# A change to a kernel

A Trainium2 kernel in Tile. Each change is traced through the code before it is run; then its result is given, and at the end why.

## The inputs

From the reference program:

~~~python
D_MODEL = 1024
BATCH = 1
SEQ = 1024
DEPTH = 1
MIX_WIDTH = D_MODEL
SB_HEADS = 8
SB_HEAD_DIM = 64
SB_WIDTH = SB_HEADS * SB_HEAD_DIM
SB_SCALE = SB_HEAD_DIM ** -0.5
MLA_HEADS = 4
QK_NOPE = 128
QK_ROPE = 64
V_DIM = 128
Q_LORA = 256
KV_LORA = 128
MLA_WIDTH = MLA_HEADS * V_DIM
MLA_SCALE = (QK_NOPE + QK_ROPE) ** -0.5
ROPE_BASE = 10000.0
IN_COLS = 3 * SB_WIDTH + Q_LORA + KV_LORA + QK_ROPE
D_FF = 4 * D_MODEL
BLOCK_Q = 128
NORM_EPS = 1e-6
_first_inputs = first_inputs
_narrow_inputs = first_inputs
DEPTH_2 = 2
BLOCK = 128
HEAD_DIM = 64
N_HEADS_FOX = 16
N_HEADS_DIL = 16
WIDTH_FOX = N_HEADS_FOX * HEAD_DIM
WIDTH_DIL = N_HEADS_DIL * HEAD_DIM
DIL_PATTERNS = ((128, 1), (512, 4), (2048, 16))
N_HEADS_RET = 4
RET_QK_DIM = 256
RET_V_DIM = 512
RET_CHUNK = 128
ROT_BASE = 10000.0
EPS = 1e-6
NEG = -1e30
N_EVEN = (DEPTH_2 + 1) // 2
N_ODD = DEPTH_2 // 2
EVEN_IN = 4 * WIDTH_FOX + N_HEADS_FOX + 4 * WIDTH_DIL
EVEN_MIX = WIDTH_FOX + WIDTH_DIL
f32 = jnp.float32
def setup_inputs(seed=0):
    out = dict(first_inputs(seed))
    for name, value in second_inputs(seed + 1).items():
        if name != "x":
            out[name + "_2"] = value
    return out
def setup_inputs(seed=0):
    import zlib
    import numpy as np
    out = dict(_drawn_inputs(seed))
    spreads = {}
    factors = {'even_norm_2': 8.0, 'even_b_f_2': 3.947, 'odd_norm_2': 64.0, 'final_norm_2': 7.38}
    for name, (base, spread) in spreads.items():
        noise = np.random.default_rng([zlib.crc32(name.encode()), seed]).standard_normal(out[name].shape)
        drawn = base * np.exp(spread * noise) if base else spread * noise
        out[name] = __import__('jax').numpy.asarray(drawn.astype(out[name].dtype))
    for name, factor in factors.items():
        out[name] = (out[name] * factor).astype(out[name].dtype)
    return out
~~~

## The kernel

This version passes the check below. Parts that the changes do not touch are left out, as marked.

~~~python
import itertools
from contextlib import ExitStack
import numpy as np
import concourse.bass as bass
import concourse.tile as tile
from concourse import mybir
F32 = mybir.dt.float32
F32R = mybir.dt.float32r
I32 = mybir.dt.int32
AF = mybir.ActivationFunctionType
ALU = mybir.AluOpType
PSUM = bass.MemoryType.PSUM
DRAM = bass.MemoryType.DRAM
P = 128
S = 1024
D = 1024
KD = D // P
NQ = S // P
HALF = 512
EPS = 1e-6
NEG = -1e30
MAGIC = 12582912.0
MLA_SCALE = 192.0 ** -0.5
def _pieces(w):
    return [(0, w)] if w <= HALF else [(0, w // 2), (w // 2, w // 2)]
CFG = dict(a_ps=(2,2,2,2), c_ps=(2,3,2,1), c_spread="ddsssttodd", seq1='s0 a0 q1 s1 q2 v1 w0 s2 c0 c1 c2 c3 q3', seq2='p s3 m0', seq3='m1 g2 m2 g3 m3', sb_abs=(0, 1, 2, 3, 4, 5, 6, 7), whi='act', oy='l', a_w=6, b_w=9, c_w=6, d_w=7, o_w=6, a_sq='vp', a_spread='ddsstttdd', vfirst=0, hp=2000, hpe=2000, c_pp=0, c_pt=3, c_vp=9, c_hp=2, a_pp=0, a_pt=2, a_st=2, a_sp=2, a_hp=2, a_f=1, a_hl=1, c_st=2, c_sp=2, d_sp=2, d_stp=1, d_sa=1, d_kt=1, w=7, c_y=('uh7','ul7'), a_R=1, a_ang='angle', a_msq='', d_late=1, d_fin=((0,4),(4,6),(6,8)), d_sc="vvvvvvpp", d_out="ddssttoo", d_at=0, d_order3=(2,3,0,1),d_il=0, d_first=0, d_order=(2,3,0,1), d_ps=(2,2,2,2))
def _run(*steps):
    steps = list(steps)
    while steps:
        for s in list(steps):
            if next(s, steps) is steps:
                steps.remove(s)
class _Tags:
    def __init__(self, pool, rest=None, **tags):
        self.pool, self.rest, self.tags = pool, rest, {k: itertools.cycle(v) for k, v in tags.items()}
    def tile(self, shape, dt, tag, name):
        if tag in self.tags:
            return self.pool.tile(shape, dt, tag=next(self.tags[tag]), name=name)
        return self.rest.tile(shape, dt, tag=tag, name=name)
class _Net:
    def __init__(self, tc, ins, out):
        self.tc, self.nc, self.i, self.out = tc, tc.nc, ins, out
        self.n = 0
        self.banks = []
        self.whi = "act"
    def name(self, s):
        self.n += 1
        return f"{s}_{self.n}"
    def pool(self, ctx, bufs=1, **k):
        return ctx.enter_context(self.tc.tile_pool(name=self.name("pool"), bufs=bufs, reuse_waits="tile", **k))
    def t(self, pool, tag, shape=(P, S), dt=F32, name=None):
        return pool.tile(list(shape), dt, tag=tag, name=self.name(name or tag))
    def load(self, out, in_):
        self.nc.sync.dma_start(out=out, in_=in_)
    def psum(self, ctx, d, s=0, t=0, o=0):
        mk = lambda n: self.pool(ctx, n, space=PSUM) if n else None
        self.dps, self.sps, self.tps, self.ops = mk(d), mk(s), mk(t), mk(o)
        self.banks = []
    def spread(self, names):
        self.banks = [{"s": self.sps, "t": self.tps, "o": self.ops, "d": self.dps}[c] for c in names]
    def bank(self):
        pool = self.banks.pop(0) if self.banks else self.dps
        return self.t(pool, "b", (P, HALF), name="dense")
    def weights(self, ctx, n=6):
        self.wp = self.pool(ctx, n)
    def weight(self, src, nk, m, hi_eng=None, lo_eng="pool"):
        st = self.t(self.wp, "w", (P, nk * m), name="wst")
        self.load(st, src)
        hi, lo = [self.t(self.wp, "w", (P, nk * m), F32R, name=n) for n in ("whi", "wlo")]
        self.split(hi, lo, st, hi_eng or self.whi, lo_eng)
        return [x.rearrange("p (k m) -> p k m", k=nk) for x in (hi, lo)]
    def split(self, hi, lo, src, hi_eng="act", lo_eng="dve"):
        nc = self.nc
        if hi_eng == "act":
            nc.scalar.activation(out=hi, in_=src, func=AF.Copy)
        else:
            nc.vector.tensor_copy(out=hi, in_=src)
        if lo_eng == "pool":
            nc.gpsimd.tensor_tensor(out=lo, in0=src, in1=hi.bitcast(F32), op=ALU.subtract)
        else:
            nc.vector.tensor_tensor(out=lo, in0=src, in1=hi.bitcast(F32), op=ALU.subtract)
    def padd(self, out, a, b, op=ALU.add):
        self.nc.gpsimd.tensor_tensor(out=out, in0=a, in1=b, op=op)
    def add(self, eng, out, a, b, op=ALU.add):
        (self.nc.vector if eng == "v" else self.nc.gpsimd).tensor_tensor(out=out, in0=a, in1=b, op=op)
    def flip(self, out, src):
        self.nc.tensor.transpose(out, src, self.ident)
    def mm3(self, ps, ah, al, bh, bl):
        nc, n = self.nc, len(ah)
        for k in range(n):
            nc.tensor.matmul(out=ps, lhsT=ah[k], rhs=bh[k], start=k == 0, stop=False)
            nc.tensor.matmul(out=ps, lhsT=ah[k], rhs=bl[k], start=False, stop=False)
            nc.tensor.matmul(out=ps, lhsT=al[k], rhs=bh[k], start=False, stop=k == n - 1)
    def project(self, src, u, evac, m=P, halves=range(2), **kw):
        uh, ul = u
        nk = len(uh)
        wh, wl = src if isinstance(src, list) else self.weight(src, nk, m, **kw)
        for h in halves:
            ps = self.bank()
            sl = slice(h * HALF, (h + 1) * HALF)
            self.mm3(ps[:m], [wh[:, k, :] for k in range(nk)], [wl[:, k, :] for k in range(nk)],
                     [uh[k][:, sl] for k in range(nk)], [ul[k][:, sl] for k in range(nk)])
            with self.tc.high_priority(offset=CFG['hpe']):
                evac(ps[:m], sl)
    def weight_t(self, src, nk, ncol, **kw):
        kk, w = min(nk, 1024 // ncol), []
        for k0 in range(0, nk, kk):
            wh, wl = self.weight(src[:, k0 * ncol:(k0 + kk) * ncol], kk, ncol, **kw)
            w += [(wh[:, k, :], wl[:, k, :]) for k in range(kk)]
        return w
    def project_t(self, *a, **kw):
        _run(self.project_t_steps(*a, **kw))
    def project_t_steps(self, src, u, evac, ncol=256, **kw):
        uh, ul = u
        nk = len(uh)
        w = src if isinstance(src, list) else self.weight_t(src, nk, ncol, **kw)
        per = HALF // ncol
        for t0 in range(0, NQ, per):
            bank = self.bank()
            for t in range(t0, t0 + per):
                ps = bank[:, (t - t0) * ncol:(t - t0 + 1) * ncol]
                ts = slice(t * P, (t + 1) * P)
                self.mm3(ps, [a[:, ts] for a in uh], [a[:, ts] for a in ul], [a for a, _ in w], [b for _, b in w])
            with self.tc.high_priority(offset=CFG['hpe']):
                for t in range(t0, t0 + per):
                    evac(t, bank[:, (t - t0) * ncol:(t - t0 + 1) * ncol])
            yield
    def values(self, src, u, rcol, dst, dv=64, **kw):
        nc = self.nc
        def evac(t, ps):
            pv = ps.rearrange("p (h d) -> p h d", d=dv)
            hi, lo = dst(t)
            if rcol is None:
                nc.scalar.activation(out=hi, in_=pv, func=AF.Copy)
                nc.vector.tensor_tensor(out=lo, in0=pv, in1=hi.bitcast(F32), op=ALU.subtract)
            else:
                r = rcol[:, t:t + 1]
                nc.scalar.activation(out=hi, in_=pv, func=AF.Copy, scale=r)
                nc.vector.scalar_tensor_tensor(out=lo, in0=pv, scalar=r, in1=hi.bitcast(F32),
                                               op0=ALU.mult, op1=ALU.subtract)
        self.project_t(src, u, evac, **kw)
    def scaled_split(self, src, g, uh, ul):
        nc = self.nc
        nc.scalar.activation(out=uh, in_=src, func=AF.Copy, scale=g)
        nc.vector.scalar_tensor_tensor(out=ul, in0=src, scalar=g, in1=uh.bitcast(F32),
                                       op0=ALU.mult, op1=ALU.subtract)
    def sumsq(self, src, acc, first, tmp, g=1.0, engs="pp"):
        nc = self.nc
        if first:
            nc.scalar.activation(out=acc, in_=src, func=AF.Square, scale=g)
        else:
            for h in range(2):
                sl = slice(h * HALF, (h + 1) * HALF)
                sq = self.t(tmp, "sq", (P, HALF))
                nc.scalar.activation(out=sq, in_=src[:, sl], func=AF.Square, scale=g)
                self.add(engs[h], acc[:, sl], acc[:, sl], sq)
    def rstd(self, out, x, n, t0, t1):
        nc = self.nc
        nc.vector.tensor_scalar(out=t0, in0=x, scalar1=1.0 / n, scalar2=EPS, op0=ALU.mult, op1=ALU.add)
        nc.scalar.activation(out=t1, in_=t0, func=AF.Ln)
        nc.scalar.activation(out=out, in_=t1, func=AF.Exp, scale=-0.5)
        nc.vector.tensor_tensor(out=t1, in0=out, in1=out, op=ALU.mult)
        nc.vector.tensor_tensor(out=t1, in0=t1, in1=t0, op=ALU.mult)
        nc.vector.tensor_scalar(out=t1, in0=t1, scalar1=-0.5, scalar2=1.5, op0=ALU.mult, op1=ALU.add)
        nc.vector.tensor_tensor(out=out, in0=out, in1=t1, op=ALU.mult)
    def rstd_col(self, accs, n, r, ts=range(NQ), scale=None):
        ps = self.bank()
        for t in ts:
            for j, a in enumerate(accs):
                self.nc.tensor.matmul(out=ps[:, t:t + 1], lhsT=a[:, t * P:(t + 1) * P], rhs=self.ones,
                                      start=j == 0, stop=j == len(accs) - 1)
        sl = slice(ts[0], ts[-1] + 1)
        x = ps[:, sl]
        if scale is not None:
            y = self.t(self.cols, "rc2", (P, NQ))[:, sl]
            self.nc.vector.tensor_tensor(out=y, in0=scale[:, sl], in1=scale[:, sl], op=ALU.mult)
            self.nc.vector.tensor_tensor(out=y, in0=x, in1=y, op=ALU.mult)
            x = y
        self.rstd(r[:, sl], x, n, self.t(self.cols, "rc0", (P, NQ))[:, sl], self.t(self.cols, "rc1", (P, NQ))[:, sl])
    def rows(self, r, R, ts=range(NQ)):
        for t0 in range(ts[0], ts[-1] + 1, 4):
            ps, n = self.bank(), min(4, ts[-1] + 1 - t0)
            for t in range(n):
                self.nc.tensor.matmul(out=ps[:, t * P:(t + 1) * P], lhsT=r[:, t0 + t:t0 + t + 1].to_broadcast([P, P]),
                                      rhs=self.ident, start=True, stop=True)
            self.nc.scalar.activation(out=R[:, t0 * P:(t0 + n) * P], in_=ps[:, 0:n * P], func=AF.Copy)
    def stack(self, dst, a, b, sl=slice(0, S)):
        self.load(dst[0:64, sl].bitcast(F32), a)
        self.load(dst[64:128, sl].bitcast(F32), b)
    def scores(self, qb, terms):
        w = S - qb * P
        for off, pw in _pieces(w):
            ps = self.t(self.sps, "b", (P, HALF), name="score")
            for j, (q, k) in enumerate(terms):
                self.nc.tensor.matmul(out=ps[:, 0:pw], lhsT=q[:, qb * P:(qb + 1) * P],
                                      rhs=k[:, qb * P + off:qb * P + off + pw],
                                      start=j == 0, stop=j == len(terms) - 1)
            yield off, pw, ps[:, 0:pw]
    def prob(self, qb):
        if self.ptag:
            return self.t(self.pp, f"p{qb}", (P, S - qb * P), name="p")
        return self.t(self.pp, "p")
# ... lines 203 to 208 left out
        for j, (off, pw, ps) in enumerate(self.scores(qb, terms)):
# ... lines 210 to 220 left out
    def sticks(self, qb, terms, mask):
# ... lines 222 to 225 left out
        for off, pw, ps in self.scores(qb, terms):
# ... lines 227 to 238 left out
        return z
    def mix(self, qp, ps, vterms):
        nc = self.nc
        o = self.t(self.ops, "b", (P, HALF), name="mixed")[:, 0:2 * P]
# ... lines 243 to 269 left out
    def head64(self, terms, mask, probs, vt, hv, od, a):
        nc = self.nc
        for qp in range(NQ // 2):
            ps = [probs(2 * qp + i, terms, mask) for i in range(2)]
            vterms = lambda kb: [(vt[kb][:, hv].rearrange("p a d -> p (a d)"), x) for x in "hl"]
            o = self.mix(qp, ps, vterms)
            d = od[64 * a:64 * a + 64, 2 * qp * P:(2 * qp + 2) * P]
            nc.scalar.activation(out=d, in_=o[0:64], func=AF.Copy)
            nc.vector.tensor_tensor(out=d, in0=d, in1=o[64:128], op=ALU.add)
            yield
    def consts(self, ctx):
        nc, tc, I = self.nc, self.tc, self.i
# ... lines 282 to 298 left out
        dr = ctx.enter_context(tc.tile_pool(name="dram", bufs=1, space=DRAM))
        d = lambda n, s=(P, S): dr.tile(list(s), F32, name=n)
        self.o_dr = [d(f"o_dr{j}") for j in range(8)]
        self.x_dr = [d(f"x_dr{j}") for j in range(8)]
        self.y_dr = [d(f"y_dr{j}") for j in range(16)]
# ... lines 304 to 311 left out
    def rope_angles(self, ak, dst):
        nc, I = self.nc, self.i
        a, k = ak[:, 0:HALF], ak[:, HALF:S]
        for h in range(2):
# ... lines 316 to 320 left out
            for j, shift in ((5, 0.0), (4, 0.25)):
# ... lines 322 to 332 left out
                self.load(self.c_dr[j][:, sl], dst)
    def u_tiles(self, pool, n=KD):
        return ([self.t(pool, f"uh{j}", dt=F32R) for j in range(n)], [self.t(pool, f"ul{j}", dt=F32R) for j in range(n)])
    def first_mix(self, life, hstack):
        nc, tc, I = self.nc, self.tc, self.i
        acc_sb, acc_m = [self.t(self.pool(hstack, side="right"), n) for n in ("acc_sb", "acc_m")]
        with ExitStack() as c1:
# ... lines 340 to 349 left out
            self.zp, hp, vp, tmp = rp(), rp(CFG['a_hp']), rp(8), rp()
            new_vt = lambda: [self.t(vp, "v", (P, 4, 2, 64), F32R) for _ in range(NQ)]
            with ExitStack() as c2:
                u = self.u_tiles(self.pool(c2))
                acc = [acc_sb, acc_m]
                xs = []
                for k in range(KD):
                    x = self.t(hp, ("q1", "q2", "k1", "k1")[k // 2]) if k < 6 else self.t(self.pp, f"p{k - 6}")
                    xs.append(x)
                w = self.weight_t(I["w_vs"][0], KD, 256, hi_eng="dve") if CFG["vfirst"] else I["w_vs"][0]
                wqk = None if CFG["vfirst"] else [self.weight(I[n][0], KD, P, hi_eng="dve") for n in ("w_qs", "w_ks")]
                for k in range(KD):
                    self.load(xs[k], I["xT"][k])
                for k in range(KD):
                    self.scaled_split(xs[k], self.g["attn"][k], u[0][k], u[1][k])
                for k in range(KD):
                    self.sumsq(xs[k], acc[k % 2], k < 2, _Tags(self.pp, sq=("p2", "p3")), engs=CFG["a_sq"])
                self.load(mask, I["smask"])
                self.spread("ooo" + CFG["a_spread"])
                self.rstd_col(acc, D, r1)
                self.rows(r1, R1)
                vt = new_vt()
                if CFG["vfirst"]:
                    self.values(w, u, r1, lambda t: (vt[t][:, :, 0, :], vt[t][:, :, 1, :]))
                self.sb_qk(0, u, R1, tmp, wqk)
                if not CFG["vfirst"]:
                    self.values(w, u, r1, lambda t: (vt[t][:, :, 0, :], vt[t][:, :, 1, :]))
                def todo(what, i):
                    nonlocal vt
# ... lines 379 to 390 left out
                    elif what == "a":
                        self.rope_angles(acc_m, self.t(tmp, CFG["a_ang"], (P, HALF)))
                for x in CFG["seq1"].split():
                    todo(x[0], int(x[1]))
            m = None
            for x in CFG["seq2"].split():
                if x[0] == "b":
                    _run(self.sb_pair(int(x[1]), hp, vt, mask, tmp, acc_sb), self.mla_head(int(x[2]), m, acc_m))
                elif x[0] == "s":
                    _run(self.sb_pair(int(x[1]), hp, vt, mask, tmp, acc_sb))
                elif x == "p":
                    m = self.mla_prep(c1)
                else:
                    _run(self.mla_head(int(x[1]), m, acc_m))
            r_sb, r_m = [self.t(self.cols, n, (P, NQ)) for n in ("r_sb", "r_m")]
            self.rstd_col([acc_sb], 512, r_sb)
            self.rows(r_sb, acc_sb)
            sb.close()
            h = self.residual(hstack)
            with ExitStack() as c2:
                yp, ytmp = self.pool(c2, 4, side="right"), _Tags(row, self.pool(c2, side="right"), y=("R1", "smask"))
                g = self.out_group(0, I["w_o"], self.o_dr, h, yp, ytmp, gain=self.g["mix"], scale=acc_sb,
                                   init=lambda m: self.load(h[m], I["xT"][m]))
                for x in CFG["seq3"].split():
                    if x == "p":
                        m = self.mla_prep(c1)
                    elif x[0] == "g":
                        _run(itertools.islice(g, int(x[1])))
                    else:
                        _run(self.mla_head(int(x[1]), m, acc_m))
                _run(g)
            self.rstd_col([acc_m], 512, r_m)
            self.rows(r_m, acc_m)
        self.next_pools(life)
        self.whi = "act"
        self.open_norm()
        self.out_proj(range(1, 2), I["w_o"], self.o_dr, h, lambda m: self.next_norm(h, m, "mlp"), self.g["mix"], acc_m, ups=[None], side="left" if CFG["oy"] == "l" else "right")
        return h
    def residual(self, hstack):
        p = self.pool(hstack, side="right")
        return [self.t(p, f"h{j}") for j in range(KD)]
    def next_pools(self, life):
        self.life = life
        self.rows_pool = self.pool(life)
        self.weights(life, CFG["w"])
        self.next_u()
    def next_u(self):
        self.up0 = getattr(self, "up", None)
        self.up = self.pool(self.life)
    def open_norm(self):
        self.nas = ExitStack()
        self.na = self.pool(self.nas, side="right")
        self.nsq = self.pool(self.nas, 2, side="right")
    def next_norm(self, h, k, g, extra=None):
        nc = self.nc
        if k == 0:
            self.un, self.R, self.r = self.u_tiles(self.up), self.t(self.rows_pool, "R"), self.t(self.rows_pool, "r", (P, NQ))
            self.acc = self.t(self.na, "acc0")
            if extra:
                self.acc2 = self.t(self.na, "acc1")
        self.scaled_split(h[k], self.g[g][k], self.un[0][k], self.un[1][k])
        for i in range(2):
            sl = slice(i * HALF, (i + 1) * HALF)
            sq = self.t(self.nsq, "sq", (P, HALF)) if k else self.acc[:, sl]
            nc.scalar.activation(out=sq, in_=h[k][:, sl], func=AF.Square)
            if extra and k:
                nc.vector.scalar_tensor_tensor(out=self.acc2[:, sl], in0=sq, scalar=self.g[extra][k], in1=self.acc2[:, sl],
                                               op0=ALU.mult, op1=ALU.add)
            elif extra:
                nc.vector.tensor_scalar(out=self.acc2[:, sl], in0=sq, scalar1=self.g[extra][k], scalar2=None, op0=ALU.mult)
            if k:
                self.add("p" if extra else "vp"[i], self.acc[:, sl], self.acc[:, sl], sq)
    def sb_qk(self, pr, u, R, tmp, ws=None):
        nc, I = self.nc, self.i
        for w, isq in zip(ws or (I["w_qs"][pr], I["w_ks"][pr]), (True, False)):
            def evac(ps, sl, isq=isq):
                f = self.t(tmp, "f", (P, HALF))
                hl = self.t(tmp, "hl", (P, 2, HALF), F32R)
                if isq:
                    nc.vector.scalar_tensor_tensor(out=f, in0=ps, scalar=0.125, in1=R[:, sl], op0=ALU.mult, op1=ALU.mult)
                else:
                    nc.vector.tensor_tensor(out=f, in0=ps, in1=R[:, sl], op=ALU.mult)
                self.split(hl[:, 0, :], hl[:, 1, :], f, "act", "pool")
                self.load(self.qk_dr[pr][0 if isq else 1][:, :, sl], hl.bitcast(F32))
            self.project(w, u, evac)
    def sb_pair(self, pr, hp, vt, mask, tmp, acc):
        od = self.t(tmp, "od")
        qd, kd = self.qk_dr[pr]
        for a in range(2):
            q1, q2, k1 = [self.t(hp, n, dt=F32R) for n in ("q1", "q2", "k1")]
            rows = slice(64 * a, 64 * a + 64)
            self.stack(k1, kd[rows, 0, :], kd[rows, 1, :])
            self.stack(q1, qd[rows, 0, :], qd[rows, 0, :])
            self.stack(q2, qd[rows, 1, :], qd[rows, 1, :])
            yield from self.head64([(q1, k1), (q2, k1)], mask, self.sticks, vt, (2 * pr + a) % 4, od, a)
        self.sumsq(od, acc, pr == 0, tmp)
        self.load(self.o_dr[pr], od)
    def values_out(self, src, u, r1, tmp):
        hold = {}
        def dst(t):
            hold[0] = self.t(tmp, "hl", (P, 4, 2, 64), F32R)
            return hold[0][:, :, 0, :], hold[0][:, :, 1, :]
        nc = self.nc
        def evac(t, ps):
            pv = ps.rearrange("p (h d) -> p h d", d=64)
            hi, lo = dst(t)
            nc.scalar.activation(out=hi, in_=pv, func=AF.Copy, scale=r1[:, t:t + 1])
            nc.vector.scalar_tensor_tensor(out=lo, in0=pv, scalar=r1[:, t:t + 1], in1=hi.bitcast(F32),
                                           op0=ALU.mult, op1=ALU.subtract)
            self.load(self.v_dr[t], hold[0].rearrange("p a b c -> p (a b c)").bitcast(F32))
        self.project_t(src, u, evac)
    def mla_c(self, j, u, R1, tmp):
        nc = self.nc
        def evac(ps, sl):
            f = self.t(tmp, "f", (P, HALF))
            nc.vector.tensor_tensor(out=f, in0=ps, in1=R1[:, sl], op=ALU.mult)
            self.load(self.c_dr[j][:, sl], f)
        self.project(self.i["w_c"][j], u, evac)
    def mla_prep(self, ctx):
        nc, I = self.nc, self.i
# ... lines 511 to 515 left out
        with ExitStack() as c2:
            tmp = self.pool(c2)
            for names, gs, (hi, lo), n, scale in (((0, 1), self.g["q_a"], q, 256, MLA_SCALE), ((2,), self.g["kv_a"], c, 128, 1.0)):
                cf = [self.t(tmp, f"cf{j}") for j in names]
                R = self.t(tmp, f"R{n if CFG["a_R"] else 0}")
# ... lines 521 to 524 left out
                self.rstd_col([R], n, rc)
                if scale != 1.0:
                    nc.vector.tensor_scalar(out=rc, in0=rc, scalar1=scale, scalar2=None, op0=ALU.mult)
                self.rows(rc, R)
                for j, f in enumerate(cf):
# ... lines 530 to 532 left out
            C, N = cs[:, 0, :], cs[:, 1, :]
            self.load(C, self.c_dr[4])
            self.load(N, self.c_dr[5])
            last = nc.scalar.activation(out=cs, in_=cs, func=AF.Sin)
            with self.tc.issue_after(last.ins):
                nc.scalar.preload_act_table_set("natural_log_exp_and_others")
            f = self.t(tmp, "cf2")
# ... lines 540 to 551 left out
            for j in range(2):
                def evac(ps, sl, j=j):
                    nc.scalar.activation(out=xf[j][:, sl], in_=ps, func=AF.Copy)
                self.project(I["w_qb"][4 + j], q, evac)
            for h in range(2):
                sl = slice(h * HALF, (h + 1) * HALF)
                for j in range(2):
# ... lines 559 to 562 left out
                    self.padd(a, a, b, ALU.add if j else ALU.subtract)
                    self.split(hl[:, 0, :], hl[:, 1, :], a, "act", "pool")
                    for k in range(2):
                        self.load(self.rq_dr[2 * j + k][:, sl], hl[:, k, :].bitcast(F32))
        return dict(q=q, c=c, rope_k=rope_k, mask=mask, hp=self.pool(ctx), vp=self.pool(ctx), tmp=None if CFG["a_msq"] else self.pool(ctx))
    def mla_head(self, hd, m, acc_m):
        nc, I = self.nc, self.i
        hp, vp = m["hp"], m["vp"]
        qn, kn, qr = [[self.t(hp, n + str(j), dt=F32R) for j in range(2)] for n in ("qn", "kn", "qr")]
        for j in range(2):
            for part in range(2):
                for r in range(2):
                    self.load(qr[j][r * 64 + 32 * part:r * 64 + 32 * part + 32].bitcast(F32),
                              self.rq_dr[2 * part + j][32 * hd:32 * hd + 32])
        for dst, w, uu in ((qn, I["w_qb"][hd], m["q"]), (kn, I["w_kb"][hd], m["c"])):
            self.project(w, uu, lambda ps, sl, dst=dst: self.split(dst[0][:, sl], dst[1][:, sl], ps))
        vt = [self.t(vp, f"v{t}", (P, 2, P), F32R) for t in range(NQ)]
        self.values(I["w_vb"][hd], m["c"], None, lambda t: (vt[t][:, 0:1, :], vt[t][:, 1:2, :]), P, ncol=P)
        terms = [(qn[0], kn[0]), (qn[0], kn[1]), (qn[1], kn[0]), (qr[0], m["rope_k"]), (qr[1], m["rope_k"])]
        od = self.t(vp, "odm")
        for qp in range(NQ // 2):
            ps = [self.softmax(2 * qp + i, terms, m["mask"]) for i in range(2)]
            o = self.mix(qp, ps, lambda kb: [(vt[kb][:, 0, :], "h"), (vt[kb][:, 0, :], "l"), (vt[kb][:, 1, :], "h")])
            nc.scalar.activation(out=od[:, 2 * qp * P:(2 * qp + 2) * P], in_=o, func=AF.Copy)
            yield
        self.sumsq(od, acc_m, hd == 0, _Tags(self.pp, sq=(CFG["a_msq"],)) if CFG["a_msq"] else m["tmp"], engs="vp")
        self.load(self.o_dr[4 + hd], od)
    def out_group(self, gr, w, y_dr, hs, yp, tmp, after=None, gain=None, scale=None, init=None):
        nc = self.nc
        yh, yl = [], []
        for k in range(4 * gr, 4 * gr + 4):
            y = self.t(tmp, "y")
            self.load(y, y_dr[k])
            a, b = self.t(yp, "yh", dt=F32R), self.t(yp, "yl", dt=F32R)
            if gain:
                self.scaled_split(y, gain[k], a, b)
            else:
                self.split(a, b, y)
            yh.append(a)
            yl.append(b)
        for m in range(KD):
            g = init(m) if init else None
            def evac(ps, sl, m=m, g=g):
                if g is not None:
                    nc.vector.scalar_tensor_tensor(out=hs[m][:, sl], in0=hs[m][:, sl], scalar=g, in1=ps,
                                                   op0=ALU.mult, op1=ALU.add)
                elif scale is not None:
                    t = self.t(tmp, "ys", (P, HALF))
                    nc.vector.tensor_tensor(out=t, in0=ps, in1=scale[:, sl], op=ALU.mult)
                    self.add("v" if sl.start else "p", hs[m][:, sl], hs[m][:, sl], t)
                else:
                    nc.vector.tensor_tensor(out=hs[m][:, sl], in0=ps, in1=hs[m][:, sl], op=ALU.add)
            self.project(w[gr, m], (yh, yl), evac)
            if after:
                after(m)
            yield
    def out_proj(self, groups, w, y_dr, hs, after, gain=None, scale=None, ups=(), side="right", stage=None):
        with ExitStack() as ctx:
            self.psum(ctx, 8)
            tmp, yp = stage or self.pool(ctx, 2), None if all(ups) else self.pool(ctx, 4, side=side)
            for gr, up in zip(groups, itertools.cycle(ups)):
                _run(self.out_group(gr, w, y_dr, hs, self.next_y(up) if up else yp, tmp,
                                    after if gr == groups[-1] else None, gain, scale))
    def mlp(self, hs):
        nc, tc, I = self.nc, self.tc, self.i
        u, R = self.un, self.R
        with ExitStack() as ctx:
            self.psum(ctx, 8)
            tmp, hp = self.pool(ctx, 2), self.pool(ctx, 5)
            self.rstd_col([self.acc], D, self.r)
            self.rows(self.r, R)
            for b in range(8):
                hid = [], []
                for j in range(4):
                    a, l = self.t(hp, "hh", dt=F32R), self.t(hp, "hl", dt=F32R)
                    def evac(ps, sl, a=a, l=l):
                        t = self.t(tmp, "mt", (P, HALF))
                        nc.vector.scalar_tensor_tensor(out=t, in0=ps, scalar=0.0, in1=R[:, sl], op0=ALU.max, op1=ALU.mult)
                        nc.scalar.activation(out=t, in_=t, func=AF.Square)
                        self.split(a[:, sl], l[:, sl], t, "act", "pool")
                    self.project(I["w_up"][4 * b + j], u, evac, hi_eng="dve")
                    hid[0].append(a)
                    hid[1].append(l)
                for m in range(KD):
                    def evac(ps, sl, m=m):
                        nc.vector.tensor_tensor(out=hs[m][:, sl], in0=ps, in1=hs[m][:, sl], op=ALU.add)
                    self.project(I["w_dn"][b, m], hid, evac, hi_eng="dve")
                    if b == 7:
                        self.load(self.x_dr[m], hs[m])
                        self.next_norm(hs, m, "fe", "final^2")
    def even_scale(self, R1):
        r1 = self.t(self.cols, "r1", (P, NQ))
        self.rstd_col([self.acc], D, r1)
        self.rstd_col([self.acc2], D, self.r, scale=r1)
        self.nc.vector.tensor_tensor(out=self.r, in0=self.r, in1=r1, op=ALU.mult)
        self.rows(self.r, self.R)
        self.rows(r1, R1)
        self.load(self.r_dr, R1)
    def even(self, hstack):
        nc, tc, I = self.nc, self.tc, self.i
        with ExitStack() as ctx:
            self.psum(ctx, *CFG["c_ps"])
            u, R, r = self.un, self.R, self.r
            row = self.pool(ctx)
            mask = self.t(row, "mask")
            w_fa = self.weight(I["w_fa"][0], KD, 16)
            self.spread(CFG["c_spread"])
            self.even_scale(mask)
            self.nas.close()
            hstack.close()
            mask = self.t(row, "mask")
            self.load(mask, I["cmask"])
            vp = self.pool(ctx, CFG['c_vp'])
            with tc.tile_pool(name=self.name("fr"), bufs=1, reuse_waits="tile") as fp:
                self.forget_rows(w_fa, u, R, fp)
            self.ptag = CFG['c_pp'] == 0
            self.pp, self.ptp = self.pool(ctx, CFG['c_pp'] or 1), self.pool(ctx, CFG['c_pt'])
            hp, tmp, odp = self.pool(ctx, CFG['c_hp']), self.pool(ctx), self.pool(ctx, 2)
            vts, stage = {}, {}
            def dense(p):
                f, pr = "fd"[p // 8], p % 8
                stage[p] = []
                for w, isq in ((I["w_q" + f][pr], True), (I["w_k" + f][pr], False)):
                    x = self.t(tmp, "qf" if isq else "kf")
                    def evac(ps, sl, isq=isq, x=x):
                        if isq:
                            nc.vector.scalar_tensor_tensor(out=x[:, sl], in0=ps, scalar=0.125, in1=R[:, sl],
                                                           op0=ALU.mult, op1=ALU.mult)
                        else:
                            nc.vector.tensor_tensor(out=x[:, sl], in0=ps, in1=R[:, sl], op=ALU.mult)
                    self.project(w, u, evac)
                    stage[p].append(x)
                if p % 2 == 0:
                    vt = vts[p // 2] = [self.t(vp, "v", (P, 4, 2, 64), F32R) for _ in range(NQ)]
                    self.values(I["w_v" + f][pr // 2], u, r, lambda t: (vt[t][:, :, 0, :], vt[t][:, :, 1, :]))
            def gate(p, od):
                g = self.t(tmp, "gate")
                def evac(ps, sl):
                    s = self.t(tmp, "sg", (P, HALF))
                    nc.vector.tensor_tensor(out=g[:, sl], in0=ps, in1=R[:, sl], op=ALU.mult)
                    self.sigmoid(s, g[:, sl])
                    self.padd(g[:, sl], g[:, sl], s, ALU.mult)
                self.project(I["w_g" + "fd"[p // 8]][p % 8], u, evac)
                self.padd(od, od, g, ALU.mult)
                self.load(self.y_dr[p], od)
            def attend(p, mask):
                fox, pr = p < 8, p % 8
                q1, q2, k1 = [[self.t(hp, n, dt=F32R) for _ in range(2)] for n in ("q1", "q2", "k1")]
                k2 = [self.t(hp, "k2", dt=F32R) for _ in range(2)] if fox else None
                for x, isq in zip(stage.pop(p), (True, False)):
                    for h in range(2):
                        sl = slice(h * HALF, (h + 1) * HALF)
                        hl = self.t(tmp, "hl", (P, 2, HALF), F32R)
                        self.split(hl[:, 0, :], hl[:, 1, :], x[:, sl], "act", "pool")
                        for a in range(2):
                            rows = slice(64 * a, 64 * a + 64)
# ... lines 719 to 738 left out
            for p in range(16):
# ... lines 740 to 745 left out
                gate(p, od)
            hs, yp = self.next_res(self.up)
            R1 = self.t(odp, "od")
            self.load(R1, self.r_dr)
            def init(m):
                self.load(hs[m], self.x_dr[m])
                self.add("p", hs[m], hs[m], R1, ALU.mult)
                return self.g["final"][m]
            _run(self.out_group(0, I["w_eo"], self.y_dr, hs, yp, _Tags(tmp, y=("qf", "kf")), init=init))
        return hs
    def next_res(self, up):
        return [self.t(up, f"u{p}{j}") for p in "hl" for j in range(4, 8)], self.next_y(up)
    def next_y(self, up, j=0):
        return _Tags(up, yh=[f"uh{j + k}" for k in range(4)], yl=[f"ul{j + k}" for k in range(4)])
    def sigmoid(self, out, x):
        nc = self.nc
        nc.scalar.activation(out=out, in_=x, func=AF.Abs)
        nc.scalar.activation(out=out, in_=out, func=AF.Exp, scale=-1.0)
        nc.scalar.activation(out=out, in_=out, func=AF.Ln, bias=1.0)
        nc.vector.scalar_tensor_tensor(out=out, in0=x, scalar=0.0, in1=out, op0=ALU.min, op1=ALU.subtract)
        nc.scalar.activation(out=out, in_=out, func=AF.Exp)
    def forget_rows(self, w, u, R, fp):
        nc, I = self.nc, self.i
        n = 16
        x, e, c, one = self.t(fp, "fx", (n, S)), self.t(fp, "fe", (n, S)), self.t(fp, "fc", (n, S + 1)), self.t(fp, "f1", (n, S), F32R)
        ch, cl, nh, nl = [self.t(fp, f, (n, S), F32R) for f in ("fch", "fcl", "fnh", "fnl")]
        def evac(ps, sl):
            nc.vector.tensor_tensor(out=x[:, sl], in0=ps, in1=R[0:n, sl], op=ALU.mult)
        self.project(w, u, evac, m=n)
        nc.vector.tensor_scalar(out=x, in0=x, scalar1=self.g["b_f"][0][0:n], scalar2=-1.0, op0=ALU.add, op1=ALU.mult)
        nc.scalar.activation(out=e, in_=x, func=AF.Abs)
        nc.scalar.activation(out=e, in_=e, func=AF.Exp, scale=-1.0)
        nc.scalar.activation(out=e, in_=e, func=AF.Ln, bias=1.0)
        nc.vector.tensor_scalar(out=x, in0=x, scalar1=0.0, scalar2=None, op0=ALU.max)
        nc.vector.memset(c[:, 0:1], 0.0)
        nc.vector.tensor_tensor_scan(out=c[:, 1:S + 1], data0=x, data1=e, initial=0.0, op0=ALU.add, op1=ALU.add)
        nc.vector.tensor_scalar(out=one, in0=x, scalar1=0.0, scalar2=1.0, op0=ALU.mult, op1=ALU.add)
        self.split(ch, cl, c[:, 0:S])
        nc.vector.tensor_scalar(out=nh, in0=ch.bitcast(F32), scalar1=-1.0, scalar2=None, op0=ALU.mult)
        nc.vector.tensor_scalar(out=nl, in0=cl.bitcast(F32), scalar1=-1.0, scalar2=None, op0=ALU.mult)
        for dst, rows in ((self.xq_dr, (one, one, ch, cl)), (self.xk_dr, (nh, nl, one, one))):
            for j, src in enumerate(rows):
                self.load(dst.rearrange("(h r) s -> h r s", r=4)[:, j, :], src.bitcast(F32))
    def odd(self, hstack):
        nc, tc, I = self.nc, self.tc, self.i
        with ExitStack() as ctx:
            self.psum(ctx, *CFG["d_ps"])
            u, R, r = self.un, self.R, self.r
            self.spread("dddsstood")
            self.rstd_col([self.acc], D, r)
            self.rows(r, R)
            self.nas.close()
            hstack.close()
            row, tmp, stp, dgp, gp, self.bns = [self.pool(ctx, n) for n in (1, 1, CFG["d_stp"], 1, 2, 4)]
            ktp = self.pool(ctx, CFG["d_kt"])
            hp = self.up0
            C, N, m01 = self.t(row, "C"), self.t(row, "N"), self.t(row, "m01", (P, P))
            ident = self.t(row, "ident_r", (P, P), F32R)
            nc.vector.tensor_copy(out=ident, in_=self.ident)
            self.load(C, I["rcos"])
            self.load(N, I["rsin"])
            self.load(m01, I["m01"])
            def dense(hd):
                qk = []
                for s, (w, dec) in enumerate((("w_rq", "gq"), ("w_rk", "gk"))):
                    G = self.t(tmp, "G")
                    self.load(G, I[dec][hd:hd + 1, :].to_broadcast([P, S]))
                    nc.vector.tensor_tensor(out=G, in0=G, in1=R, op=ALU.mult)
                    x1 = self.t(tmp, "rx0")
                    t = [self.t(hp, f"uh{4 * s + j}", dt=F32R) for j in range(4)]
                    def evac(ps, sl):
                        nc.vector.tensor_tensor(out=x1[:, sl], in0=ps, in1=G[:, sl], op=ALU.mult)
                    self.project(I[w][hd, 0], u, evac)
                    def evac(ps, sl):
                        x2 = self.t(tmp, "rx1", (P, HALF))
                        nc.vector.tensor_tensor(out=x2, in0=ps, in1=G[:, sl], op=ALU.mult)
                        for j, (xa, xb) in enumerate(((x1[:, sl], x2), (x2, x1[:, sl]))):
                            a, b = self.t(tmp, "ra", (P, HALF)), self.t(tmp, "rb", (P, HALF))
                            nc.vector.tensor_tensor(out=a, in0=xa, in1=C[:, sl], op=ALU.mult)
                            self.padd(b, xb, N[:, sl], ALU.mult)
                            nc.vector.tensor_tensor(out=a, in0=a, in1=b, op=ALU.add if j else ALU.subtract)
                            self.split(t[2 * j][:, sl], t[2 * j + 1][:, sl], a, "act", "pool")
                    self.project(I[w][hd, 1], u, evac)
                    qk.append(t)
                vt = [self.t(hp, f"ul{t}", dt=F32R).rearrange("p (a b c) -> p a b c", a=2, b=2) for t in range(NQ)]
                for g in range(2):
                    self.values(I["w_rv"][hd, g], u, r, lambda t: (vt[t][:, 0, g:g + 1, :], vt[t][:, 1, g:g + 1, :]), 256)
                return qk[0], qk[1], vt
            def gate(hd):
                for g in range(2):
                    def evac(t, ps):
                        x, s = self.t(gp, "gx", (P, 256)), self.t(gp, "gs", (P, 256))
                        nc.vector.tensor_scalar(out=x, in0=ps, scalar1=r[:, t:t + 1], scalar2=None, op0=ALU.mult)
                        self.sigmoid(s, x)
                        self.padd(x, x, s, ALU.mult)
                        self.load(self.z_dr[hd][:, t, g * 256:(g + 1) * 256], x)
                    yield from self.project_t_steps(I["w_rg"][hd, g], u, evac)
            def state(c, k, vt, st):
                kt = []
# ... lines 845 to 857 left out
            def retain(hd, q, k, vt):
                late = []
                order = CFG["d_order"] if hd < 3 else CFG["d_order3"]
                for qp in order:
# ... lines 862 to 933 left out
    def group_norm(self, hd, qb, o, tmp):
        nc = self.nc
        st, mv = self.t(self.bns, "bst", (P, 6)), self.t(self.bns, "bmv", (P, 2))
        sc, t0, t1 = [self.t(self.bns, n, (P, 1)) for n in ("bsc", "bt0", "bt1")]
# ... lines 938 to 948 left out
        for c in range(4):
            self.load(self.y_dr[4 * hd + c][:, qb * P:(qb + 1) * P], yt[:, c, :])
    def final(self, hs, row, tmp):
        nc, w, up = self.nc, self.i["w_oo"], self.up0
        R, acc, r = self.t(row, "C"), self.t(row, "N"), self.t(self.cols, "r1", (P, NQ))
        yp = self.next_y(up)
# ... lines 955 to 969 left out
        for t0, t1 in CFG["d_fin"]:
# ... lines 971 to 988 left out
_GAINS = [("attn", 8), ("final", 8), ("even", 8), ("mlp", 8), ("odd", 8), ("final2", 8), ("mix", 8),
# ... lines 990 to 1010 left out
def _pack(w, m=P):
    w = np.asarray(w)
    k, e = w.shape
    return w.reshape(k // P, P, e // m, m).transpose(2, 1, 0, 3).reshape(e // m, P, k // P * m)
def _col(g):
    return np.asarray(g).reshape(-1, P).T
def _layout(x, positions, attn_norm_g, w_in, q_a_norm_g, w_q_b, kv_a_norm_g, w_kv_b, sb_out_norm_g,
# ... lines 1018 to 1026 left out
    g = [_col(attn_norm_g[0]), _col(final_norm_g), _col(even_norm_2[0]), _col(mlp_norm_g[0]), _col(odd_norm_2[0]),
         _col(final_norm_2), _col(sb_out_norm_g[0]), _col(mla_out_norm_g[0]), _col(q_a_norm_g[0]),
         _col(kv_a_norm_g[0]), np.tile(freq, 4)[:, None], bf]
# ... lines 1030 to 1059 left out
def build(tc, ins, out, phases="ABCD"):
    net = _Net(tc, ins, out)
    with ExitStack() as life, ExitStack() as hstack:
# ... lines 1063 to 1082 left out
        if "C" in phases:
# ... lines 1084 to 1086 left out
            net.open_norm()
            def after(m):
                net.load(net.h_dr[m], h[m])
                net.next_norm(h, m, "odd")
# ... lines 1091 to 1099 left out
def kernel(**inputs):
# ... lines 1101 to 1104 left out
    ins = {k: nc.dram_tensor(f"in_{k}_dram", v.shape, mybir.dt.from_np(v.dtype), kind="ExternalInput").ap()
           for k, v in arrays.items()}
    out = nc.dram_tensor("out_0_dram", (KD, P, S), F32, kind="ExternalOutput").ap()
# ... lines 1108 to 1113 left out
~~~

## The check

Each version is built for the chip and then run in the instruction-level simulator with its race detector on. The run must end, and the outputs must be finite and agree with the reference within bounds. A version can fail by a data race, a semaphore race, a deadlock, NaN or inf, wrong values, a read of memory that it has not written, or a refusal by the build. The simulator fills memory that was never written with NaN and refuses most reads of bytes that still belong to an earlier tile. Tile gives a tile its slot at its first write; tiles of one tag take their slots in the order in which the code first writes them, while other ready work may be reordered; a deadlock over slots is found when the kernel is built.

## Change 1, to the kernel above

~~~diff
--- before.py
+++ after.py
@@ -43,6 +43,7 @@
         self.n = 0
         self.banks = []
         self.whi = "act"
+        self.started = None
     def name(self, s):
         self.n += 1
         return f"{s}_{self.n}"
@@ -91,7 +92,7 @@
             nc.tensor.matmul(out=ps, lhsT=ah[k], rhs=bh[k], start=k == 0, stop=False)
             nc.tensor.matmul(out=ps, lhsT=ah[k], rhs=bl[k], start=False, stop=False)
             nc.tensor.matmul(out=ps, lhsT=al[k], rhs=bh[k], start=False, stop=k == n - 1)
-    def project(self, src, u, evac, m=P, halves=range(2), **kw):
+    def products(self, src, u, m=P, halves=range(2), **kw):
         uh, ul = u
         nk = len(uh)
         wh, wl = src if isinstance(src, list) else self.weight(src, nk, m, **kw)
@@ -100,8 +101,13 @@
             sl = slice(h * HALF, (h + 1) * HALF)
             self.mm3(ps[:m], [wh[:, k, :] for k in range(nk)], [wl[:, k, :] for k in range(nk)],
                      [uh[k][:, sl] for k in range(nk)], [ul[k][:, sl] for k in range(nk)])
-            with self.tc.high_priority(offset=CFG['hpe']):
-                evac(ps[:m], sl)
+            yield ps[:m], sl
+    def project(self, src, u, evac, **kw):
+        started, self.started = self.started, None
+        for ps, sl in started or self.products(src, u, **kw):
+            evac(ps, sl)
+    def start(self, *a, **kw):
+        self.started = list(self.products(*a, **kw))
     def weight_t(self, src, nk, ncol, **kw):
         kk, w = min(nk, 1024 // ncol), []
         for k0 in range(0, nk, kk):
@@ -121,9 +127,8 @@
                 ps = bank[:, (t - t0) * ncol:(t - t0 + 1) * ncol]
                 ts = slice(t * P, (t + 1) * P)
                 self.mm3(ps, [a[:, ts] for a in uh], [a[:, ts] for a in ul], [a for a, _ in w], [b for _, b in w])
-            with self.tc.high_priority(offset=CFG['hpe']):
-                for t in range(t0, t0 + per):
-                    evac(t, bank[:, (t - t0) * ncol:(t - t0 + 1) * ncol])
+            for t in range(t0, t0 + per):
+                evac(t, bank[:, (t - t0) * ncol:(t - t0 + 1) * ncol])
             yield
     def values(self, src, u, rcol, dst, dv=64, **kw):
         nc = self.nc
@@ -419,12 +424,13 @@
                     else:
                         _run(self.mla_head(int(x[1]), m, acc_m))
                 _run(g)
+        self.next_pools(life)
+        self.whi = "act"
+        def late():
             self.rstd_col([acc_m], 512, r_m)
             self.rows(r_m, acc_m)
-        self.next_pools(life)
-        self.whi = "act"
         self.open_norm()
-        self.out_proj(range(1, 2), I["w_o"], self.o_dr, h, lambda m: self.next_norm(h, m, "mlp"), self.g["mix"], acc_m, ups=[None], side="left" if CFG["oy"] == "l" else "right")
+        self.out_proj(range(1, 2), I["w_o"], self.o_dr, h, lambda m: self.next_norm(h, m, "mlp"), self.g["mix"], acc_m, ups=[None], late=late, side="left" if CFG["oy"] == "l" else "right")
         return h
     def residual(self, hstack):
         p = self.pool(hstack, side="right")
@@ -587,7 +593,7 @@
             yield
         self.sumsq(od, acc_m, hd == 0, _Tags(self.pp, sq=(CFG["a_msq"],)) if CFG["a_msq"] else m["tmp"], engs="vp")
         self.load(self.o_dr[4 + hd], od)
-    def out_group(self, gr, w, y_dr, hs, yp, tmp, after=None, gain=None, scale=None, init=None):
+    def out_group(self, gr, w, y_dr, hs, yp, tmp, after=None, gain=None, scale=None, init=None, late=None):
         nc = self.nc
         yh, yl = [], []
         for k in range(4 * gr, 4 * gr + 4):
@@ -600,6 +606,9 @@
                 self.split(a, b, y)
             yh.append(a)
             yl.append(b)
+        if late:
+            self.start(w[gr, 0], (yh, yl))
+            late()
         for m in range(KD):
             g = init(m) if init else None
             def evac(ps, sl, m=m, g=g):
@@ -616,19 +625,20 @@
             if after:
                 after(m)
             yield
-    def out_proj(self, groups, w, y_dr, hs, after, gain=None, scale=None, ups=(), side="right", stage=None):
+    def out_proj(self, groups, w, y_dr, hs, after, gain=None, scale=None, ups=(), side="right", stage=None, late=None):
         with ExitStack() as ctx:
             self.psum(ctx, 8)
             tmp, yp = stage or self.pool(ctx, 2), None if all(ups) else self.pool(ctx, 4, side=side)
             for gr, up in zip(groups, itertools.cycle(ups)):
                 _run(self.out_group(gr, w, y_dr, hs, self.next_y(up) if up else yp, tmp,
-                                    after if gr == groups[-1] else None, gain, scale))
+                                    after if gr == groups[-1] else None, gain, scale, late=late))
     def mlp(self, hs):
         nc, tc, I = self.nc, self.tc, self.i
         u, R = self.un, self.R
         with ExitStack() as ctx:
             self.psum(ctx, 8)
             tmp, hp = self.pool(ctx, 2), self.pool(ctx, 5)
+            self.start(I["w_up"][0], u, hi_eng="dve")
             self.rstd_col([self.acc], D, self.r)
             self.rows(self.r, R)
             for b in range(8):
@@ -665,8 +675,8 @@
             u, R, r = self.un, self.R, self.r
             row = self.pool(ctx)
             mask = self.t(row, "mask")
-            w_fa = self.weight(I["w_fa"][0], KD, 16)
             self.spread(CFG["c_spread"])
+            self.start(I["w_fa"][0], u, m=16)
             self.even_scale(mask)
             self.nas.close()
             hstack.close()
@@ -674,7 +684,7 @@
             self.load(mask, I["cmask"])
             vp = self.pool(ctx, CFG['c_vp'])
             with tc.tile_pool(name=self.name("fr"), bufs=1, reuse_waits="tile") as fp:
-                self.forget_rows(w_fa, u, R, fp)
+                self.forget_rows(I["w_fa"][0], u, R, fp)
             self.ptag = CFG['c_pp'] == 0
             self.pp, self.ptp = self.pool(ctx, CFG['c_pp'] or 1), self.pool(ctx, CFG['c_pt'])
             hp, tmp, odp = self.pool(ctx, CFG['c_hp']), self.pool(ctx), self.pool(ctx, 2)
@@ -792,6 +802,7 @@
             self.psum(ctx, *CFG["d_ps"])
             u, R, r = self.un, self.R, self.r
             self.spread("dddsstood")
+            self.start(I["w_rq"][0, 0], u)
             self.rstd_col([self.acc], D, r)
             self.rows(r, R)
             self.nas.close()
~~~

### Trace

1. Hunks in order.
 - `__init__`: adds `self.started = None`.
 - `project` is split into `products` (weights, banks, matmuls, `yield ps[:m], sl`), `project` (evacuates the started list or a fresh generator) and `start` (issues both halves at once and keeps the two banks). `high_priority` is gone.
 - `project_t_steps`: `high_priority` is gone; same banks and slices.
 - `first_mix`: `rstd_col([acc_m], 512, r_m)` and `rows(r_m, acc_m)` move out of the `c1` block into `late`, which is passed to `out_proj`.
 - `out_group`: with `late`, starts `w[gr, 0]` and then calls `late()`. `out_proj` forwards it.
 - `mlp`: starts `w_up[0]` before `rstd_col`.
 - `even`: the `w_fa` weight is no longer preloaded; `start(..., m=16)` comes after `spread`. `forget_rows` gets the raw source.
 - `odd`: starts `w_rq[0, 0]` after `spread("dddsstood")` and before `rstd_col`.

2. `products` and `project`. Half 0 takes a bank, runs 3·nk matmuls and yields; the evac follows; half 1 repeats this. For an ordinary call the order is the old one. The yielded value is already `ps[:m]` and is passed on as `ps`, so the shape is unchanged. Keywords `m`, `hi_eng` and `halves` go through `**kw`. Losing `high_priority` changes only order; Tile still tracks the dependencies. No fault here.

3. Does `list(self.products(...))` hold both banks? Yes. Two `self.bank()` calls happen with no reader emitted between them. Their readers are emitted only in the next `project`. Each site must therefore afford two held banks for everything that the first evac depends on.

4. Site `out_group` with `late`. `self.psum(ctx, 8)` gives `dps` eight slots and empties `banks`. Started banks: 2. `rstd_col` takes 1, and `rows` over t0 = 0 and 4 takes 2. The total is 5 of 8. The next `project` is m = 0, whose source would be `w[1, 0]`; the started one is `w[gr, 0]` with gr = 1. They match. The evac multiplies by `scale[:, sl]`, which is `acc_m`, rewritten by `rows` before it in code order. `rstd_col` reads `acc_m` before `rows` overwrites it.

5. Are the tiles used by `late` still alive after `c1` closes? `acc_m` comes from a pool on `hstack`. `r_m` comes from `self.cols`, whose creation is not printed, but `even_scale` and `final` use `self.cols` long after, so it outlives `c1`. The last writer of `acc_m` is the `sumsq` of the MLA heads, emitted inside `c1`, and its order is tracked. The weights come from `next_pools`, called before `out_proj`: three "w" tiles of seven slots. This closes.

6. Site `mlp`. Again eight slots: 2 + 1 + 2 = 5. `u = self.un` is filled by `next_norm` for all eight m before `mlp` runs. The first `project` is b = 0, j = 0, `w_up[0]`, the same source and `hi_eng="dve"`. Its evac reads `R[:, sl]`, written by `rows(self.r, R)` out of separate banks. The later loops find `started` set to None. Correct values.

7. Site `even`. `c_ps=(2,3,2,1)`, spread "ddsssttodd". `start` takes d, d. `even_scale` runs `rstd_col` (s), `rstd_col` (s), `rows` (s, t) and `rows` (t, o). That is three s of 3, two t of 2 and one o of 1, so no slot is reused. `forget_rows` is the first `project`; its `m=n` with n = 16 equals the started m = 16, and `R[0:n, sl]` is ready from `rows(self.r, self.R)`. The two trailing d names go to the next dense work, whose first writes wait for the `forget_rows` evacs. Those evacs need only R, so they can run. The weight tile of 8·16 columns fits the "w" tag. No cycle.

8. Site `odd`. `self.psum(ctx, *CFG["d_ps"])` with `d_ps=(2,2,2,2)` gives `dps` two slots of tag "b". The names are d, d, d, s, s, t, o, o, d. Before the change, `rstd_col` took d0, `rows` took d1 and then a third d, which reused d0 after `rstd` had read it. Nothing was held, so it drained.

9. After the change, `start(I["w_rq"][0, 0], u)` pops d, d: half 0 in slot 0, half 1 in slot 1. `rstd_col([self.acc], D, r)` then calls `self.bank()`, and the third name is d again. Its first matmul into `ps[:, 0:1]` needs one of the two slots released.

10. Which instruction releases slot 0 or 1? Only the reader of the started banks, in `dense`: `nc.vector.tensor_tensor(out=x1[:, sl], in0=ps, in1=G[:, sl], op=ALU.mult)`. `G` is computed by `tensor_tensor(out=G, in0=G, in1=R, ...)`. `R` is written by `rows(r, R)`, whose matmuls read `r`. `r` is written by `rstd` from the very bank that cannot be given a slot. The chain is: third d tile → release of a started tile → evac → G → R → r → third d tile. It is a cycle.

11. Can reordering break it? Tiles of one tag are first written in code order, so the started tiles come first. Both are written ahead of their evac, and no other reader of them exists. The call to `dense(0)` is in lines left out of `odd`. Any `project` placed there comes after `rstd_col` in the code, and every printed evac in `odd` that could consume the list reads G, and so R. `R` here is `self.R`, allocated in `next_norm`; could an older content satisfy the read? No: the read is traced after `rows(r, R)` writes it, so it depends on that write. The spread string is printed, and `bank()` has no fallback to another pool while names remain.

12. Forecast: steps 4 to 7 leave the other three sites sound. The `odd` site asks for three live tiles from a two-slot PSUM pool with a circular dependence, on every schedule. The slot search should find this when the kernel is built, before any value is computed. A deadlock is expected.

Verdict before the run: it deadlocks (chance of passing: 3 in 100).

### Result

The version deadlocked.

~~~text
DeadlockException: Deadlock detected!
Tile uh4_6784_33975 (needed by I-34038, InstDMACopy from kernel.py::55) is waiting for a slot of tag 'uh4' of pool 'pool_5700' (bufs=1); all of that tag's slots are held by uh4_5830_26666.
Tile ul4_6788_33979 (needed by I-34364, InstDMACopy from kernel.py::55) is waiting for a slot of tag 'ul4' of pool 'pool_5700' (bufs=1); all of that tag's slots are held by ul4_5838_26674.
Tile uh5_6785_33976 (needed by I-34102, InstDMACopy from kernel.py::55) is waiting for a slot of tag 'uh5' of pool 'pool_5700' (bufs=1); all of that tag's slots are held by uh5_5831_26667.
Tile ul5_6789_33980 (needed by I-34493, InstDMACopy from kernel.py::55) is waiting for a slot of tag 'ul5' of pool 'pool_5700' (bufs=1); all of that tag's slots are held by ul5_5839_26675.
Tile uh6_6786_33977 (needed by I-34171, InstDMACopy from kernel.py::55) is waiting for a slot of tag 'uh6' of pool 'pool_5700' (bufs=1); all of that tag's slots are held by uh6_5832_26668.
Tile ul6_6790_33981 (needed by I-34557, InstDMACopy from kernel.py::55) is waiting for a slot of tag 'ul6' of pool 'pool_5700' (bufs=1); all of that tag's slots are held by ul6_5840_26676.
Tile G_5940_27215 (needed by I-27216, InstDMACopy from kernel.py::55) is waiting for a slot of tag 'G' of pool 'pool_5909' (bufs=1); all of that tag's slots are held by G_5919_27117.
Tile uh7_6787_33978 (needed by I-34235, InstDMACopy from kernel.py::55) is waiting for a slot of tag 'uh7' of pool 'pool_5700' (bufs=1); all of that tag's slots are held by uh7_5833_26669.
Tile ul7_6791_33982 (needed by I-34698, InstDMACopy from kernel.py::55) is waiting for a slot of tag 'ul7' of pool 'pool_5700' (bufs=1); all of that tag's slots are held by ul7_5841_26677.
Tile dense_5903_27056 (needed by I-27057, InstMatmult from kernel.py::175) is waiting for a slot of tag 'b' of pool 'pool_5894' (bufs=2); all of that tag's slots are held by dense_5901_27006, dense_5902_27031.
[cut]
~~~

## Trying a fix

Steps 8 to 10 found it: dense_5903 is the bank of `rstd_col`, and dense_5901 and dense_5902 are the started halves holding both slots (bufs=2). The message is cut. A repair must bank the statistics elsewhere; the other three starts have room.

~~~diff
--- before.py
+++ after.py
@@ -802,5 +802,5 @@
             self.psum(ctx, *CFG["d_ps"])
             u, R, r = self.un, self.R, self.r
-            self.spread("dddsstood")
+            self.spread("ddssttood")
             self.start(I["w_rq"][0, 0], u)
             self.rstd_col([self.acc], D, r)
~~~

The start keeps d, d; `rstd_col` takes s and `rows` takes s, t, so r, R and G no longer need a held bank. The names left, t, o, o, d, serve the next two projections, and only the last d waits for a started evac. Each pool's two slots suffice, and all nine names are used as before. What remains is a second fault hidden behind the deadlock, or a first `project` in left-out lines other than the likely `dense(0)`. Chance of passing: 87 in 100.

The patched version passed the check.

The run confirms that nothing else in the change fails the check; the patched version was not run on a chip. The patch cures the fault: the statistics no longer wait for a held bank, and all four early starts stay. It gives up no part of the change. The "must" above is too strong: with the started halves in the two s banks and the statistics left in d, as in "ssdddtood", the printed code would have no such cycle either; that order was not run. That `dense(0)` supplies the first `project` rests on left-out lines, as the forecast says with "likely".

## Why change 1 failed

The rule comes from the code and the message: a held tile keeps its slot until its reader has run, so no tile on the way to that reader may need the same slot.

Before the change no bank was held across `rstd_col` and `rows`. The third d tile reused a slot once `rstd` had read it.

On a chip. The build stops while the instructions are being ordered, so no program exists and nothing reaches a chip.

The trace in hindsight. The forecast before the run was right, and steps 8 to 10 decided it.

Step 11 notes that the call to `dense` is left out. The printed `evac` bodies in `dense` that `project` calls depend on `G`, and `gate` uses `project_t_steps`, which does not consume a started list, so no printed reader in `odd` could release the started tiles without `G`. The left-out lines are settled only by the message, in which the started tiles still hold both slots.

The patched version differs in one string and keeps the other three started sites. Its pass bears out, under the check, the verdict of steps 4 to 7 that those sites are sound.

To carry over. When a change issues matmuls early and holds their PSUM tiles until a later evac, count the slots of each pool that the bank order names, from the early start to everything that evac depends on. The held tiles plus the tiles on that path must fit, even where the old order reused a slot safely, except that a tile on that path may reuse a slot whose release does not wait for the evac.
